# A change to a kernel

A Trainium2 kernel in Tile for eight cores. Each change is traced through the code before it is run; then its result is given, and at the end why.

## The inputs

From the reference program:

~~~python
D_MODEL = 1024
BATCH = 1
SEQ = 128
DEPTH = 1
DEC_BATCH = 1
DEC_SEQ = 256
PAST_LEN = 128
GRID_W = 64
N_HEADS = 8
HEAD_DIM = 64
V_DIM = 2 * HEAD_DIM
AXIS_DIM = HEAD_DIM // 2
ROPE_THETA = 10000.0
N_FOURIER_GROUPS = 4
FOURIER_GROUP = D_MODEL // N_FOURIER_GROUPS
D_FF = 2816
N_EXPERTS = 8
TOP_K = 2
Q_BLOCK = 128
EPS = 1e-6
SUBLN_EPS = 1e-5
N_MOD = 6
LAMBDA_INIT_0 = 0.8 - 0.6 * math.exp(-0.3 * 0)
kernel_name = "hybrid_diffattn_fnet_prefix_diffusion_step"
F32 = jnp.float32
_drawn_inputs = setup_float32
def setup_float32(seed: int = 0) -> dict:
    key = jax.random.key(0)
    ks = iter(jax.random.split(key, 40))
    nrm = lambda shape, s: jax.random.normal(next(ks), shape, F32) * s
    gain = lambda n: 1.0 + 0.02 * jax.random.normal(next(ks), (n,), F32)
    d = D_MODEL
    inv_d = d ** -0.5
    return {
        "x_prompt": nrm((BATCH, SEQ, d), 1.0),
        "x_sample": nrm((DEC_BATCH, DEC_SEQ, d), 1.0),
        "c": nrm((DEC_BATCH, d), 1.0),
        "cache_k_0": nrm((DEC_BATCH, PAST_LEN, N_HEADS, 2 * HEAD_DIM), 1.0),
        "cache_v_0": nrm((DEC_BATCH, PAST_LEN, N_HEADS, V_DIM), 1.0),
        "c_ctx": nrm((d,), 1.0),
        "ada_w_0": nrm((d, N_MOD * d), 0.5 * inv_d),
        "ada_b_0": nrm((N_MOD * d,), 0.02),
        "norm1_g_0": gain(d),
        "norm2_g_0": gain(d),
        "w_qkv_0": nrm((d, 3 * N_HEADS * 2 * HEAD_DIM), inv_d),
        "lambda_q1_0": nrm((HEAD_DIM,), 0.1),
        "lambda_k1_0": nrm((HEAD_DIM,), 0.1),
        "lambda_q2_0": nrm((HEAD_DIM,), 0.1),
        "lambda_k2_0": nrm((HEAD_DIM,), 0.1),
        "subln_g_0": gain(V_DIM),
        "w_o_0": nrm((N_HEADS * V_DIM, d), inv_d),
        "w_gu_0": nrm((d, 2 * D_FF), inv_d),
        "w_down_0": nrm((D_FF, d), D_FF ** -0.5),
        "ada_w_1": nrm((d, N_MOD * d), 0.5 * inv_d),
        "ada_b_1": nrm((N_MOD * d,), 0.02),
        "norm1_g_1": gain(d),
        "norm2_g_1": gain(d),
        "w_fourier_1": nrm((d, d), inv_d),
        "w_router_1": nrm((d, N_EXPERTS), inv_d),
        "w_gu_e_1": nrm((N_EXPERTS, d, 2 * D_FF), inv_d),
        "w_down_e_1": nrm((N_EXPERTS, D_FF, d), D_FF ** -0.5),
        "final_norm_g": gain(d),
    }
def setup_float32(seed=0):
    import zlib
    import numpy as np
    out = dict(_drawn_inputs(seed))
    spreads = {}
    factors = {'norm1_g_0': 3.117,
     'norm2_g_0': 5.082,
     'lambda_k1_0': 3.571,
     'lambda_q2_0': 3.299,
     'lambda_k2_0': 4.447,
     'subln_g_0': 8.0,
     'norm1_g_1': 52.994,
     'norm2_g_1': 8.987,
     'final_norm_g': 9.599,
     'cache_k_0': 8.0,
     'cache_v_0': 8.0}
    for name, (base, spread) in spreads.items():
        noise = np.random.default_rng([zlib.crc32(name.encode()), seed]).standard_normal(out[name].shape)
        drawn = base * np.exp(spread * noise) if base else spread * noise
        out[name] = __import__('jax').numpy.asarray(drawn.astype(out[name].dtype))
    for name, factor in factors.items():
        out[name] = (out[name] * factor).astype(out[name].dtype)
    return out
def setup_inputs():
    return {k: jnp.asarray(v).astype(jnp.bfloat16) for k, v in setup_float32(0).items()}
~~~

## The kernel

This version passes the check below. Parts that the changes do not touch are left out, as marked.

~~~python
import math
import numpy as np
import concourse.bass as bass
from concourse import mybir
BF = mybir.dt.bfloat16
F32 = mybir.dt.float32
F16 = mybir.dt.float16
U32 = mybir.dt.uint32
I32 = mybir.dt.int32
AF = mybir.ActivationFunctionType
ALU = mybir.AluOpType
AX = mybir.AxisListType
# ... lines 13 to 30 left out
def _tables():
    rows = 4
    row = np.repeat(np.arange(rows), 64).astype(np.float64)
    col = np.tile(np.arange(64), rows).astype(np.float64)
# ... lines 35 to 61 left out
def kernel(tc, ins, outs):
    nc = tc.nc
    V, S, G, T = nc.vector, nc.scalar, nc.gpsimd, nc.tensor
    h16_np, f32_np = _tables()
    h16_d = nc.inline_tensor(h16_np, name="tab16")
    f32_d = nc.inline_tensor(f32_np, name="tab32")
    pid = nc.partition_id()
    with tc.sbuf_pool(name="sb", bufs=1) as pool, tc.psum_pool(name="pp", bufs=8) as pp:
        PAR = {mybir.EngineType.PE, mybir.EngineType.Activation, mybir.EngineType.DVE}
# ... lines 71 to 77 stand in the diff
                "sel5": "Y2", "e0r": "Y8", "lgr": "Y8"}
        def sb(shape, dt, name):
            tag = TAGS.get(name, name)
            return pool.tile(shape, dt, name=name, tag=tag)
        def scr(name, dt=F32):
            return pool.tile([128, 384 if dt == F32 else 768], dt, name=name, tag="f384", bufs=7)
        def ps(name):
            return pp.tile([128, 512], F32, name=name, tag="ps")
        def ps16(name):
            return pp.tile([128, 1024], F16, name=name, tag="ps")
        def psb(name):
            return pp.tile([128, 1024], BF, name=name, tag="ps")
# ... lines 90 to 95 left out
        def warm(n, gate=None, cols=512):
            p = ps("warm")
            lhs = wz[:, 0:128] if gate is None else gate
            for _ in range(n):
                T.matmul(p[:, 0:cols], lhs, wz[:, 0:cols], start=True, stop=True)
# ... lines 101 to 109 left out
        ada_sb = sb([128, 12288], BF, "ada")
        ada0, ada1 = ada_sb[:, 0:6144], ada_sb[:, 6144:12288]
# ... lines 112 to 130 left out
        I32T, O32 = tf[:, 0:128], tf[:, 128:256]
# ... lines 132 to 134 left out
        rope = [pool.tile([128, 512], F32, name=f"rope{t}", tag="sgm", bufs=2) for t in range(2)]
# ... lines 136 to 145 left out
        def load_small(anchor):
            def go_(o, i):
                after(nc.gpsimd.dma_start(out=o, in_=i), anchor)
            for i, nm in enumerate(("lambda_q1_0", "lambda_k1_0", "lambda_q2_0", "lambda_k2_0")):
                go_(lamv[:, i, :], ins[nm][:].rearrange("(o f) -> o f", o=1).broadcast_to([128, 64]))
# ... lines 151 to 164 left out
        wgu = sb([128, 8, 704], BF, "wgu")
# ... lines 166 to 169 left out
        def load(o, i, anchor):
            after(nc.sync.dma_start(out=o, in_=i), anchor)
        def load_base(anchor):
            load(wo[:], ins["w_o_0"][:, :].rearrange("(k p) n -> p k n", p=128), anchor)
            for h in range(3):
                load(ada1[:, 2048 * h:2048 * h + 2048], ins["ada_w_1"][:, 2048 * h:2048 * h + 2048], anchor)
            load(th2[:], h16_d[:, 256:2310], anchor)
            for j in range(2):
                load(wf[:, j, :, :], wfr[:, j], anchor)
            for u in range(2):
                for h in range(2):
                    load(wgu[:, 4 * h:4 * h + 4, 352 * u:352 * u + 352], wgr[:, 4 * h:4 * h + 4, bass.ds(pid * 352 + 2816 * u, 352)], anchor)
            load(wd[:, 0:2, :], ins["w_down_0"][0:256, :].rearrange("(k p) n -> p k n", p=128), anchor)
            load(wd[0:96, 2, :], ins["w_down_0"][256:352, :], anchor)
# ... lines 184 to 190 left out
        def load_experts(n, anchor):
            for _ in range(n):
# ... lines 193 to 195 left out
                if isinstance(p, int):
                    if p in (0, 12, 18):
                        h = (0, 12, 18).index(p)
                        wedt.append(sb([128, (12, 6, 4)[h], 1024], BF, ("wedA", "wedB", "wedC")[h]))
                    base = 0 if p < 12 else 12 if p < 18 else 18
                    load(wedt[-1][:, p - base:p - base + 2], edr[:, p:p + 2], anchor)
                else:
                    g, u, k = p
                    lo, hi = 512 * g, min(512 * g + 512, 2816)
                    if g >= len(weg):
                        weg.append(sb([128, 8, 2, hi - lo], BF, f"weg{g}"))
                    load(weg[g][:, 4 * k:4 * k + 4, u, :], egr[:, 4 * k:4 * k + 4, 2816 * u + lo:2816 * u + hi], anchor)
        def exchange(moves):
            with tc.collective(replica_groups=GROUPS, shared_outs=[m[0] for m in moves], sems=len(moves)) as cc:
                for sem, (dst, src, kind, pat) in zip(cc.sems, moves):
                    inc = cc.remote_dma_broadcast_einops(dst, src, remote_sem=sem, **{kind: pat})
                    cc.wait_inc(sem, inc, acquire=[dst])
        def gather(dst, src):
            return (dst, src, "repeat", "R p f -> S p R f")
        def alltoall(dst, src):
            return (dst, src, "rearrange", "R p S f -> S p R f")
        def rsqrt(out, in_):
            n = in_.shape[1]
            G.tensor_tensor(out=out, in0=in_, in1=nhalf[:, 0:n], op=ALU.pow)
        ec = sb([128, 2], F32, "ec")
        S.activation(ec[:], cT[:], AF.Exp, scale=-1.0)
        V.tensor_scalar(out=ec[:], in0=ec[:], scalar1=1.0, scalar2=None, op0=ALU.add)
        V.reciprocal(ec[:], ec[:])
        sc32 = sb([128, 2], F32, "sc32")
        V.tensor_tensor(out=sc32[:], in0=ec[:], in1=cT[:], op=ALU.mult)
        s4 = sb([128, 2, 2], F16, "s4")
        V.tensor_copy(s4[:, :, 0], sc32[:])
        V.tensor_tensor(out=s4[:, :, 1], in0=sc32[:], in1=s4[:, :, 0], op=ALU.subtract)
        def ada(wt, cols, pt, base):
            for n, c0 in enumerate(cols):
                T.matmul(pt[:, base + 4 * n:base + 4 * n + 4], wt[:, c0:c0 + 128], s4[:].rearrange("p c h -> p (c h)"), start=True, stop=True)
        warm(12)
        pa = ps("pa")
        ada(ada0, [128 * i for i in range(16)], pa, 0)
        e0s = sb([128, 32], F32, "e0s")
        anchor_e0 = V.tensor_reduce(out=e0s[:], in_=pa[:, 0:64].rearrange("p (n h) -> p n h", h=2), op=ALU.add, axis=AX.X)
# ... lines 237 to 242 left out
        for h in range(4):
# ... lines 244 to 247 left out
            dst = xTb[:, 2 * h:2 * h + 2, :].rearrange("p j n -> p (j n)")
            if h % 2:
                S.copy(dst, px[:, 0:768])
            else:
                V.tensor_copy(dst, px[:, 0:768])
# ... lines 253 to 258 left out
        V.tensor_reduce(out=m0[:].rearrange("p a b c -> p (a b c)"), in_=e0r[:].rearrange("p r f -> p f r"), op=ALU.add, axis=AX.X)
        V.tensor_tensor(out=m0[:].rearrange("p a b c -> p (a b) c"), in0=m0[:].rearrange("p a b c -> p (a b) c"),
                        in1=bT1[:, 0:16].unsqueeze(2).broadcast_to([128, 16, 2]), op=ALU.add)
        a1 = sb([128, 8, 2], F32, "a1")
        V.scalar_tensor_tensor(out=a1[:], in0=m0[:, 1], scalar=1.0, in1=bT1[:, 48:56].unsqueeze(2).broadcast_to([128, 8, 2]), op0=ALU.add, op1=ALU.mult)
        sh4 = sb([128, 8, 2, 2], F16, "sh4")
        V.tensor_copy(sh4[:, :, :, 0], m0[:, 0])
        V.tensor_tensor(out=sh4[:, :, :, 1], in0=m0[:, 0], in1=sh4[:, :, :, 0], op=ALU.subtract)
        hh = sb([128, 8, 384], F16, "hh")
        hl = sb([128, 8, 384], F16, "hl")
        pq = [ps(f"pq{t}") for t in range(3)]
        psw0 = ps("psw0")
        wqf = wqkv[:].rearrange("p k t n -> p k (t n)")
        def qkv(j, t):
            T.matmul(pq[t][:, 0:384], hh[:, j, 128 * t:128 * t + 128], wqf[:, j, :], start=(j == 0), stop=False, skip_group_check=True)
            return T.matmul(pq[t][:, 0:256], hl[:, j, 128 * t:128 * t + 128], wqf[:, j, 0:256], start=False, stop=(j == 7), skip_group_check=True)
        anchor_qkv = None
        for j in range(8):
            for st, lo, hi in STREAMS:
                if j in (2, 6):
                    V.tensor_scalar(out=hh[:, j, lo:hi], in0=xTb[:, j, lo:hi], scalar1=a1[:, j, st:st + 1], scalar2=None, op0=ALU.mult)
                else:
# ... lines 281 to 287 stand in the diff
        load_base(anchor_qkv)
        sq = sb([128, 1024], F32, "sq")
        ss0 = sb([128, 3], F32, "ss0")
        r0 = sb([128, 3], F32, "r0")
        for t in range(3):
            S.activation(sq[:], xt[:, t, :], AF.Square, accum_out=ss0[:, t:t + 1])
        V.tensor_scalar(out=r0[:], in0=ss0[:], scalar1=1.0 / 1024, scalar2=1e-6, op0=ALU.mult, op1=ALU.add)
        rsqrt(r0[:], r0[:])
        xT = pool.tile([128, 384], F32, name="xT", tag="res", bufs=2)
        G.tensor_copy(xT[:], xTb[:, bass.ds(pid, 1), :].rearrange("p o n -> p (o n)"))
# ... lines 298 to 308 left out
        of = sb([128, 3], F32, "of")
# ... lines 310 to 314 left out
        e1r = sb([128, 8, 160], F32, "e1r")
        oT = pool.tile([128, 384], F16, name="oT", tag="s16", bufs=2)
# ... lines 317 to 319 left out
        W = (128, 384, 384)
        order = tc.manual_schedule(engines=PAR)
        order.__enter__()
        pv2 = psb("pv2")
        T.transpose(pv2[:, 0:96], vb[:], IB[0:96, 0:96])
        T.transpose(pv2[:, 128:169], vg[:], IB[0:41, 0:41])
        V.tensor_copy(bT[:], pv2[:, 0:96])
# ... lines 327 to 342 stand in the diff
        def evac_q(t):
            qr[t] = scr("qr")
            V.scalar_tensor_tensor(out=qr[t][:], in0=pq[t][:, 0:384], scalar=r0[:, t:t + 1], in1=sWb[:, min(t, 1), :], op0=ALU.mult, op1=ALU.add)
        def rope_rot(t):
            t1[t], t2 = scr("t1"), scr("t2")
            (G if t == 2 else V).tensor_tensor(out=t1[t][:, 0:256], in0=qr[t][:, 0:256], in1=rope[t - 1][:, 0:256], op=ALU.mult)
            pv4 = qr[t][:, 0:256].rearrange("p (b h f) -> p b h f", h=2, f=16)
# ... lines 350 to 353 left out
            V.tensor_tensor(out=t1[t][:, 0:256], in0=t1[t][:, 0:256], in1=t2[:, 0:256], op=ALU.add)
        pqT, pkT = ps("pqT"), ps("pkT")
        def tr(t, x):
            T.transpose(pqT[:, 128 * t:128 * t + 128], x[:, 0:128], I32T)
            T.transpose(pkT[:, 128 * t:128 * t + 128], x[:, 128:256], I32T)
        sps = {}
        def scores(t):
            for m in range(2):
                sps[t, m] = ps("s")[:, 0:W[t]]
# ... lines 363 to 365 left out
        def row_max(t):
            for m in range(2):
                V.tensor_reduce(out=mx[:, t, m:m + 1], in_=sps[t, m], op=ALU.max, axis=AX.X)
            V.tensor_scalar(out=mx[:, t, :], in0=mx[:, t, :], scalar1=-0.125, scalar2=None, op0=ALU.mult)
        ee, at, aT, po = {}, {}, {}, {}
        def exps(t):
            for m in range(2):
                ee[t, m] = scr("ee")
                S.activation(ee[t, m][:, 0:W[t]], sps[t, m], AF.Exp, bias=mx[:, t, m:m + 1], scale=0.125, accum_out=su[:, t, m:m + 1])
        def mix(t):
            V.reciprocal(c0[:, t, :], su[:, t, :])
            V.scalar_tensor_tensor(out=ra[:, t:t + 1], in0=su[:, t, 0:1], scalar=c0[:, t, 1:2], in1=nlam[:], op0=ALU.mult, op1=ALU.mult)
            at[t] = pool.tile([128, 384], F16, name="at", tag="at", bufs=2)
            V.scalar_tensor_tensor(out=at[t][:, 0:W[t]], in0=ee[t, 1][:, 0:W[t]], scalar=ra[:, t:t + 1], in1=ee[t, 0][:, 0:W[t]], op0=ALU.mult, op1=ALU.add)
        def at_transpose(t):
            pat = ps16("pat")
            for b in range(W[t] // 128):
                T.transpose(pat[:, 128 * b:128 * b + 128], at[t][:, 128 * b:128 * b + 128], I16)
            aT[t] = pool.tile([128, 384], F16, name="aT", tag="aT", bufs=2)
            S.copy(aT[t][:, 0:W[t]], pat[:, 0:W[t]])
        def av(t):
            po[t] = ps("po")
            vs = [v16[:, 0, :]] if t == 0 else [v16[:, 1, :], v16[:, 2, :], vc[:]]
            for b in range(len(vs)):
                T.matmul(po[t][:, 0:128], aT[t][:, 128 * b:128 * b + 128], vs[b], start=(b == 0), stop=(b == len(vs) - 1))
        def square(t):
            osq = scr("osq")
            S.activation(osq[:, 0:128], po[t][:, 0:128], AF.Square, scale=c0[:, t, 0:1], accum_out=orr[:, t:t + 1])
# ... lines 394 to 397 left out
        S.copy(qT[:, 0:128], pqT[:, 0:128])
        S.copy(kT[:, 0:128], pkT[:, 0:128])
        evac_q(1)
        rope_rot(1)
        pb2 = ps("pb2")
        ada(ada0, [128 * i for i in range(16, 32)], pb2, 0)
        scores(0)
        ada(ada0, [128 * i for i in range(32, 48)], pb2, 64)
        tr(1, t1[1])
        S.copy(kT[:, 384:512], pkc[:, 0:128])
        S.copy(v16[:, 0, :], qr[0][:, 256:384])
        S.copy(kv[:], qr[0][:, 128:384])
        S.copy(v16[:, 1, :], qr[1][:, 256:384])
        evac_q(2)
# ... lines 412 to 426 stand in the diff
        exps(0)
        row_max(1)
        exps(1)
        row_max(2)
# ... lines 431 to 448 stand in the diff
        warm(6, aT[2][:, 0:128])
        poT = ps16("poT")
        on = sb([128, 3, 128], F16, "on")
        for t in range(3):
            if t == 1:
                S.mul(on[:, t, :], po[t][:, 0:128], of[:, t:t + 1])
            else:
# ... lines 456 to 458 left out
        V.tensor_scalar(out=oT[:], in0=poT[:, 0:384], scalar1=gT[:, 40:41], scalar2=None, op0=ALU.mult)
        oR = sb([128, 8, 384], F16, "oR")
        exchange([gather(oR[:], oT[:])])
        sil = sb([128, 1], F32, "sil")
        S.activation(sil[:], on[:, 1, 0:1], AF.Silu)
        wcs = sb([128, 4, 2, 2, 128], F16, "wcs")
        for it in range(2):
            for k, tab in enumerate((C256, S256)):
                pw = ps("pw")
# ... lines 468 to 474 stand in the diff
            V.tensor_reduce(out=f, in_=e1r[:, :, r0_:r0_ + 16 * n].rearrange("p r f -> p f r"), op=ALU.add, axis=AX.X)
            f = md[:].rearrange("p a b c -> p (a b) c")
            V.tensor_tensor(out=f, in0=f, in1=bT[:, b0:b0 + 8 * n].unsqueeze(2).broadcast_to([128, 8 * n, 2]), op=ALU.add)
            mo = sb([128, n, 2], F32, name + "o")
            V.tensor_copy(mo[:], md[:, :, bass.ds(pid, 1), :].rearrange("p a o c -> p a (o c)"))
            return md, mo
        go = sb([128, 4], F32, "go")
# ... lines 482 to 484 left out
        sh16 = sb([128, 3, 8, 2], F16, "sh16")
        def scale_own(i, mo, n):
            V.tensor_scalar(out=ao[:, i, :], in0=mo[:, n, :], scalar1=1.0, scalar2=go[:, i:i + 1], op0=ALU.add, op1=ALU.mult)
        G1_0, G2_0 = mo0[:, 0], mo0[:, 3]
        scale_own(0, mo0, 2)
        V.tensor_copy(sh16[:, 0], md0[:, 1])
        def residual(name, psum, x, g):
            y = pool.tile([128, 384], F32, name=name, tag="res", bufs=2)
# ... lines 493 to 498 stand in the diff
        x2 = residual("x2", pwo, xT, G1_0)
        def send_norm(name, x, a, filler):
            xs = pool.tile([128, 384], F16, name=name + "s", tag="s16", bufs=2)
            for st, lo, hi in STREAMS:
                S.mul(xs[:, lo:hi], x[:, lo:hi], a[:, st:st + 1])
            xr = sb([128, 8, 384], F16, name + "r")
            x_sq = scr(name + "q")
            V.tensor_tensor(out=x_sq[:], in0=x[:], in1=x[:], op=ALU.mult)
            pss = ps(name + "p")
# ... lines 508 to 511 left out
            sr = sb([128, 8, 3], F32, name + "t")
            exchange([gather(xr[:], xs[:]), gather(sr[:], so[:])])
            filler(xs[:, 256:384])
            ssum = sb([128, 3], F32, name + "u")
            V.tensor_reduce(out=ssum[:], in_=sr[:].rearrange("p r t -> p t r"), op=ALU.add, axis=AX.X)
            V.tensor_scalar(out=ssum[:], in0=ssum[:], scalar1=1.0 / 1024, scalar2=1e-6, op0=ALU.mult, op1=ALU.add)
            r = sb([128, 3], F32, name + "v")
            rsqrt(r[:], ssum[:])
# ... lines 520 to 542 stand in the diff
        G1_1, G2_1 = mo1[:, 2], mo1[:, 5]
        hid = sb([128, 3, 384], F16, "hid")
        rb2 = None
        anchor_ffn = None
        for f, (f0, f1) in enumerate(FF):
            w = f1 - f0
            pg = []
            for u in range(2):
                p = ps("pgu")
                for k in range(8):
                    m = T.matmul(p[0:w, 0:384], wgu[:, k, 352 * u + f0:352 * u + f1], xr2[:, k, :], start=(k == 0), stop=(k == 7))
# ... lines 554 to 559 stand in the diff
                    rb2 = sb([128, 384], F32, "rb2")
                    S.copy(rb2[:], pb[:, 0:384])
            tg, tu, sg = scr("tg"), scr("tu"), scr("sg")
            V.tensor_tensor(out=tg[0:w, :], in0=pg[0][0:w, 0:384], in1=rb2[0:w, :], op=ALU.mult)
            V.tensor_tensor(out=tu[0:w, :], in0=pg[1][0:w, 0:384], in1=rb2[0:w, :], op=ALU.mult)
            for st, lo, hi in STREAMS:
                S.activation(sg[0:w, lo:hi], tg[0:w, lo:hi], AF.Silu, bias=sw[0:w, 2 * f, st:st + 1])
                V.scalar_tensor_tensor(out=hid[0:w, f, lo:hi], in0=tu[0:w, lo:hi], scalar=sw[0:w, 2 * f + 1, st:st + 1], in1=sg[0:w, lo:hi], op0=ALU.add, op1=ALU.mult)
        load_experts(6, anchor_ffn)
        kv2 = sb([128, 256], BF, "kv2")
        after(G.tensor_copy(kv2[:], kv[:]), anchor_ffn)
        kvr = sb([128, 8, 256], BF, "kvr")
        exchange([gather(kvr[:], kv2[:])])
        dn = sb([128, 8, 384], F16, "dn")
# ... lines 574 to 577 left out
        def evac(c):
            down(c, 2)
            if c % 2:
                S.copy(dn[:, c, :], pd[c][:, 0:384])
            else:
                V.tensor_copy(dn[:, c, :], pd[c][:, 0:384])
        for c in range(5):
            pd[c] = ps("pdn")
# ... lines 586 to 589 left out
        for c in range(5, 8):
            pd[c] = ps("pdn")
# ... lines 592 to 595 left out
        exchange([alltoall(dr[:], dn[:])])
        rows = sb([128, 7, 128], F32, "rows")
        vecs = (G1_1[:, 0:1], G1_1[:, 1:2], ao[:, 2, 0:1], ao[:, 2, 1:2], G2_1[:, 0:1], G2_1[:, 1:2], go[:, 3:4])
        for lo, hi in ((0, 4), (4, 7)):
            pr = ps("pr")
            for i in range(lo, hi):
                T.matmul(pr[:, 128 * (i - lo):128 * (i - lo) + 128], vecs[i].broadcast_to([128, 128]), I32T, start=True, stop=True, skip_group_check=True)
            S.copy(rows[:, lo:hi].rearrange("p n f -> p (n f)"), pr[:, 0:128 * (hi - lo)])
        ga = sb([128, 2, 128], F32, "ga")
        V.tensor_tensor(out=ga[:], in0=rows[:, 0:2], in1=rows[:, 2:4], op=ALU.mult)
        shg = sb([128, 2], F32, "shg")
        psh = ps("psh")
        for k in range(8):
            T.matmul(psh[:, 0:2], wcs[:, k // 2, k % 2, 0, :], sh16[:, 1, k, :], start=(k == 0), stop=(k == 7))
        V.tensor_tensor(out=shg[:], in0=psh[:, 0:2], in1=G1_1, op=ALU.mult)
        wr32 = sb([128, 8, 8], F32, "wr32")
        V.tensor_copy(wr32[:], wr[:])
        wra = sb([128, 2, 8], F32, "wra")
        for st in range(2):
            V.tensor_scalar(out=wra[:, st, :], in0=wro[:], scalar1=ao[:, 2, st:st + 1], scalar2=None, op0=ALU.mult)
        pz = ps("pz")
        for k in range(8):
            T.matmul(pz[0:2, 0:8], md1[:, 3, k, :], wr32[:, k, :], start=(k == 0), stop=(k == 7))
        zs = sb([2, 8], F32, "zs")
        V.tensor_copy(zs[:], pz[0:2, 0:8])
# ... lines 621 to 627 stand in the diff
            m = T.matmul(pds[:, 0:384], I16, dr[:, j, :], start=(j == 0), stop=(j == 7))
            anchor_e4 = anchor_e4 or m
        x3 = residual("x3", pds, x2, G2_0)
        load_experts(1, anchor_e4)
        x3f = scr("x3f")
# ... lines 633 to 639 stand in the diff
            if 1 in parts:
                V.tensor_tensor(out=out[:, 128:384].rearrange("p (t f) -> p t f", t=2), in0=a[:, 128:384].rearrange("p (t f) -> p t f", t=2),
                                in1=i[:, 1].unsqueeze(1).broadcast_to([128, 2, 128]), op=ALU.mult)
        def fill_fourier(gate):
            S.copy(x3f[:], x3[:])
            for st, lo, L in ((0, 0, 128), (1, 128, 256)):
                V.scalar_tensor_tensor(out=x3f[:, lo:lo + 1], in0=shg[:, st:st + 1], scalar=math.sqrt(L / 256.0), in1=x3[:, lo:lo + 1], op0=ALU.mult, op1=ALU.add)
            warm(4, gate)
            ptm = ps("ptm")
            for t in range(3):
# ... lines 650 to 656 stand in the diff
        V.tensor_scalar(out=r3s[:, 1:3], in0=r3[:, 1:3], scalar1=1.0 / 256, scalar2=None, op0=ALU.mult)
        ab = sb([128, 3, 256], F16, "ab")
        anchor_mix = None
        def feat(t):
            nonlocal anchor_mix
            p = ps("pab")
            for k in range(8):
                m = T.matmul(p[:, 0:256], xr3[:, k, 128 * t:128 * t + 128], wcs[:, k // 2, k % 2].rearrange("p c n -> p (c n)"), start=(k == 0), stop=(k == 7))
# ... lines 665 to 667 left out
            else:
                S.mul(ab[:, t, :], p[:, 0:256], r3s[:, t:t + 1])
        pmx, pmy, pmt, plg = ps("pmx"), ps("pmy"), ps("pmt"), ps("plg")
        x4 = pool.tile([128, 384], F32, name="x4", tag="res", bufs=2)
        x4q, xkt = scr("x4q"), scr("xkt")
        def logits(t):
            T.matmul(plg[:, 9 * t:9 * t + 8], x4[:, 128 * t:128 * t + 128], wra[:, min(t, 1), :], start=True, stop=True, skip_group_check=True)
            T.matmul(plg[:, 9 * t + 8:9 * t + 9], x4q[:, 128 * t:128 * t + 128], O32[:, 0:1], start=True, stop=True, skip_group_check=True)
# ... lines 676 to 680 left out
        T.matmul(pmt[:, 0:128], C128, ab[:, 0, 0:128], start=True, stop=False, skip_group_check=True)
        T.matmul(pmt[:, 0:128], NS128, ab[:, 0, 128:256], start=False, stop=True, skip_group_check=True)
        feat(2)
        V.scalar_tensor_tensor(out=x4[:, 0:128], in0=pmx[:, 0:128], scalar=G1_1[:, 0:1], in1=x3f[:, 0:128], op0=ALU.mult, op1=ALU.add)
# ... lines 685 to 688 left out
        for o in range(2):
            for i, (t, k) in enumerate(KT):
                T.matmul(pmt[:, 128 + 128 * o:256 + 128 * o], (NS256 if k else C256)[:, t - 1, 128 * o:128 * o + 128], ab[:, t, 128 * k:128 * k + 128], start=(i == 0), stop=(i == 3), skip_group_check=True)
        logits(0)
        V.scalar_tensor_tensor(out=x4[:, 128:384], in0=pmy[:, 0:256], scalar=G1_1[:, 1:2], in1=x3f[:, 128:384], op0=ALU.mult, op1=ALU.add)
# ... lines 694 to 698 left out
        S.copy(lgo[:], plg[:, 0:27])
        xk = pool.tile([128, 384], F16, name="xk", tag="s16", bufs=2)
        V.tensor_tensor(out=xk[:], in0=xkt[:], in1=x3ta[:, 0:384], op=ALU.add)
        xkr = sb([128, 8, 384], F16, "xkr")
        lgr = sb([128, 8, 27], F32, "lgr")
        exchange([gather(lgr[:], lgo[:]), gather(xkr[:], xk[:])])
        pz2 = ps("pz2")
        T.matmul(pz2[:, 0:24], O32[0:2, :], zd[:].rearrange("p s e -> p (s e)"), start=True, stop=True)
        S.copy(swr[:].rearrange("p s e -> p (s e)"), pz2[:, 0:24])
# ... lines 708 to 714 stand in the diff
        warm(8, xk[:, 256:384])
        load_experts(99, anchor_x4)
        nc.sync.dma_start(out=outs[2][0], in_=kvr[:, :, 0:128])
        nc.sync.dma_start(out=outs[3][0], in_=kvr[:, :, 128:256])
        lg0 = sb([128, 3, 9], F32, "lg0")
        V.tensor_reduce(out=lg0[:].rearrange("p t e -> p (t e)"), in_=lgr[:].rearrange("p r f -> p f r"), op=ALU.add, axis=AX.X)
        r4 = sb([128, 3], F32, "r4")
        V.tensor_scalar(out=r4[:], in0=lg0[:, :, 8], scalar1=1.0 / 1024, scalar2=1e-6, op0=ALU.mult, op1=ALU.add)
        rsqrt(r4[:], r4[:])
        warm(7, xkr[:, 7, 0:128])
# ... lines 725 to 727 left out
        V.tensor_tensor(out=lg[:], in0=lg0[:, :, 0:8], in1=r4[:].unsqueeze(2).broadcast_to([128, 3, 8]), op=ALU.mult)
        V.tensor_tensor(out=lg[:], in0=lg[:], in1=swr[:], op=ALU.add)
# ... lines 730 to 737 left out
        V.tensor_tensor(out=k0[:], in0=IOTA8, in1=tif[:, :, 0:1].broadcast_to([128, 3, 8]), op=ALU.is_equal)
        V.tensor_tensor(out=k1[:], in0=IOTA8, in1=tif[:, :, 1:2].broadcast_to([128, 3, 8]), op=ALU.is_equal)
        mk = sb([128, 3, 8], F16, "mk")
        V.tensor_tensor(out=mk[:], in0=k0[:], in1=k1[:], op=ALU.add)
        ppos = ps("ppos")
        mkf = mk[:].rearrange("p t e -> p (t e)")
        T.matmul(ppos[:, 0:24], U16, mkf, start=True, stop=False, skip_group_check=True)
        T.matmul(ppos[:, 8:24], O16, mkf[:, 0:16], start=False, stop=False, skip_group_check=True)
        T.matmul(ppos[:, 16:24], O16, mkf[:, 0:8], start=False, stop=True, skip_group_check=True)
        pnt = ps("pnt")
        for t in range(3):
            T.matmul(pnt[:, 0:8], O16, mkf[:, 8 * t:8 * t + 8], start=(t == 0), stop=(t == 2))
        warm(3, xkr[:, 7, 0:128])
        pos = sb([128, 3, 8], F32, "pos")
        V.scalar_tensor_tensor(out=pos[:].rearrange("p t e -> p (t e)"), in0=ppos[:, 0:24], scalar=1.0, in1=mkf, op0=ALU.add, op1=ALU.mult)
        V.tensor_scalar(out=pos[:], in0=pos[:], scalar1=-1.0, scalar2=None, op0=ALU.add)
        poso = sb([128, 3], F32, "poso")
        V.tensor_copy(poso[:], pos[:, :, bass.ds(pid, 1)].rearrange("p t o -> p (t o)"))
        def gate_weights():
            zz = sb([128, 3], F32, "zz")
            V.tensor_tensor(out=zz[:], in0=top[:, :, 1], in1=top[:, :, 0], op=ALU.subtract)
            G.tensor_tensor(out=zz[:], in0=etab[:, 0:3], in1=zz[:], op=ALU.pow)
            gt = sb([128, 2, 3], F32, "gt")
            V.tensor_scalar(out=gt[:, 0, :], in0=zz[:], scalar1=1.0, scalar2=None, op0=ALU.add)
            V.reciprocal(gt[:, 0, :], gt[:, 0, :])
            V.tensor_tensor(out=gt[:, 1, :], in0=zz[:], in1=gt[:, 0, :], op=ALU.mult)
            gates = sb([128, 3, 8], F32, "gates")
            V.tensor_tensor(out=gates[:], in0=k0[:], in1=gt[:, 0, :].unsqueeze(2).broadcast_to([128, 3, 8]), op=ALU.mult)
            gk = sb([128, 3, 8], F32, "gk")
# ... lines 767 to 779 stand in the diff
                V.tensor_scalar(out=po_[:], in0=poso[:], scalar1=-128.0 * b, scalar2=None, op0=ALU.add)
                V.tensor_scalar(out=pa_[:], in0=pos[:], scalar1=-128.0 * b, scalar2=None, op0=ALU.add)
            selr = pool.tile([128, 3, 128], F16, name="selr", tag="aT", bufs=2)
            sel1 = pool.tile([128, 3, 128], F16, name="sel1", tag="aT", bufs=2)
            for t in range(3):
                V.tensor_scalar(out=selr[:, t, :], in0=IOTA, scalar1=po_[:, t:t + 1], scalar2=r4[:, t:t + 1], op0=ALU.is_equal, op1=ALU.mult)
            for t in range(3):
                V.tensor_scalar(out=sel1[:, t, :], in0=IOTA, scalar1=po_[:, t:t + 1], scalar2=None, op0=ALU.is_equal)
# ... lines 788 to 795 stand in the diff
                for k in range(4):
                    j = 4 * q + k
                    o = phg[q][:, 128 * k:128 * k + 128]
                    for t in range(3):
                        T.matmul(o, xkr[:, j, 128 * t:128 * t + 128], selr[:, t, :], start=(t == 0), stop=False, skip_group_check=True)
# ... lines 801 to 817 stand in the diff
                tiles = list(range(4 * g, min(4 * g + 4, 22)))
                pgt = ps("pgt")
                put = ps("put")
                for u, p in ((0, pgt), (1, put)):
                    blocks = [(0, 8)]
                    if g == 0 and u == 0:
                        blocks = [(0, 8)]
                    for k0_, k1_ in blocks:
                        for n, f in enumerate(tiles):
                            for k in range(k0_, k1_):
                                T.matmul(p[:, 128 * n:128 * n + 128], weg[g][:, k, u, 128 * n:128 * n + 128], hg[:, k, :], start=(k == 0), stop=(k == 7), skip_group_check=True)
                wn = 128 * len(tiles)
                sgm = pool.tile([128, 512], F32, name="sgm", tag="sgm", bufs=2)
# ... lines 831 to 837 stand in the diff
            py = [ps("py0"), ps("py1")]
# ... lines 839 to 851 stand in the diff
                if e % 2:
                    V.tensor_copy(cw[:, e, :], p[:, 0:384])
                else:
                    S.copy(cw[:, e, :], p[:, 0:384])
            pc = ps("pc")
            for t in range(3):
                for e in range(8):
                    T.matmul(pc[:, 128 * t:128 * t + 128], cw[:, e, 128 * t:128 * t + 128], yr[:, e, :], start=(e == 0), stop=(e == 7), skip_group_check=True)
            return pc
        pc = expert(0)
# ... lines 862 to 874 stand in the diff
                for t in range(3):
                    c = slice(128 * t, 128 * t + 128)
                    V.tensor_tensor(out=xb[:, c], in0=pcb[:, c], in1=rows[:, 4 + min(t, 1)], op=ALU.mult)
                    V.tensor_tensor(out=x5[:, c], in0=x5[:, c], in1=xb[:, c], op=ALU.add)
        order = tc.manual_schedule(engines=PAR)
        order.__enter__()
# ... lines 881 to 887 stand in the diff
        r5 = sb([128, 3], F32, "r5")
        V.tensor_reduce(out=r5[:], in_=fsr[:].rearrange("p r t -> p t r"), op=ALU.add, axis=AX.X)
        V.tensor_scalar(out=r5[:], in0=r5[:], scalar1=1.0 / 1024, scalar2=1e-6, op0=ALU.mult, op1=ALU.add)
        rsqrt(r5[:], r5[:])
# ... lines 892 to 900 stand in the diff
~~~

## The check

Each version is built for the chip and then run in the instruction-level simulator with its race detector on. The run must end, and the outputs must be finite and agree with the reference within bounds. A version can fail by a data race, a semaphore race, a deadlock, NaN or inf, wrong values, a read of memory that it has not written, or a refusal by the build. The simulator fills memory that was never written with NaN and refuses most reads of bytes that still belong to an earlier tile. Tile gives a tile its slot at its first write; tiles of one tag take their slots in the order in which the code first writes them, while other ready work may be reordered; a deadlock over slots is found when the kernel is built.

## Change 1, to the kernel above

~~~diff
--- before.py
+++ after.py
@@ -71,7 +71,7 @@
         TAGS = {"ada": "W1", "wedA": "W1", "xTb": "W2", "wedB": "W2", "wqkv": "W3", "kvr": "W3", "wedC": "W3",
                 "xt": "X1", "oR": "X1", "dr": "X1", "xkr": "X1", "yb": "X1",
                 "hh": "X2", "n2r": "X2", "n3r": "X2", "hd": "X2",
-                "hl": "X3", "e1r": "X3", "dn": "X3", "cw": "X3", "fr": "X3",
+                "hl": "X3", "e1r": "X3", "dn": "X3", "cw": "X3", "fr": "X2",
                 "wgu": "G4", "weg4": "G4", "wd": "G5", "weg5": "G5", "sq": "weg0", "lamv": "weg1", "lp": "weg2",
                 "sWb": "Y2", "wcs": "Y2", "qT": "Y3", "rb2": "Y3", "ab": "Y3", "selt": "Y6", "yr": "Y6", "wf": "Y6", "sw0": "weg3",
                 "wo": "Y7", "hg": "Y7", "kT": "Y4", "hid": "Y4", "yo": "Y4",
@@ -281,7 +281,6 @@
                     S.mul(hh[:, j, lo:hi], xTb[:, j, lo:hi], a1[:, j, st:st + 1])
             for st, lo, hi in STREAMS:
                 V.scalar_tensor_tensor(out=hl[:, j, lo:hi], in0=xTb[:, j, lo:hi], scalar=a1[:, j, st:st + 1], in1=hh[:, j, lo:hi], op0=ALU.mult, op1=ALU.subtract)
-            T.matmul(psw0[0:4, 0:384], sh4[:, j].rearrange("p c h -> p (c h)"), wqf[:, j, :], start=(j == 0), stop=(j == 7), skip_group_check=True)
             for t in (0, 1):
                 last = qkv(j, t)
             anchor_qkv = anchor_qkv or last
@@ -327,16 +326,18 @@
         V.tensor_copy(gT[:], pv2[:, 128:169])
         V.tensor_tensor(out=lp[:], in0=lamv[:, 0:4:2, :], in1=lamv[:, 1:4:2, :], op=ALU.mult)
         V.tensor_reduce(out=ls[:], in_=lp[:], op=ALU.add, axis=AX.X)
+        for j in range(8):
+            T.matmul(psw0[0:4, 0:384], sh4[:, j].rearrange("p c h -> p (c h)"), wqf[:, j, :], start=(j == 0), stop=(j == 7), skip_group_check=True)
         S.copy(sw0[:, 0, :], psw0[0:4, 0:384])
         V.tensor_tensor(out=sw0[:, 1, :], in0=psw0[0:4, 0:384], in1=sw0[:, 0, :], op=ALU.subtract)
-        for j in range(4):
+        for j in range(5):
             qkv(j, 2)
         swb = [ps(f"swb{c}") for c in range(2)]
         for c in range(2):
             for h in range(2):
                 T.matmul(swb[c][:, 0:384], SEL[:, c, :], sw0[:, h, :], start=(h == 0), stop=(h == 1))
             S.copy(sWb[:, c, :], swb[c][:, 0:384])
-        for j in range(4, 8):
+        for j in range(5, 8):
             qkv(j, 2)
         qr = [None] * 3
         t1 = [None] * 3
@@ -412,15 +413,16 @@
         rope_rot(2)
         S.copy(v16[:, 2, :], qr[2][:, 256:384])
         S.activation(le[:], ls[:], AF.Exp)
-        ada(ada1, [128 * i for i in range(24)], pb2, 128)
+        ada(ada1, [128 * i for i in range(12)], pb2, 128)
+        warm(4)
         tr(2, t1[2])
         V.tensor_copy(qT[:, 128:384], pqT[:, 128:384])
         S.copy(kT[:, 128:384], pkT[:, 128:384])
-        ada(ada1, [128 * i for i in range(24, 36)], pb2, 224)
+        ada(ada1, [128 * i for i in range(12, 24)], pb2, 176)
         scores(1)
         anchor_sc = scores(2)
         load_experts(2, anchor_sc)
-        ada(ada1, [128 * i for i in range(36, 48)], pb2, 272)
+        ada(ada1, [128 * i for i in range(24, 48)], pb2, 224)
         row_max(0)
         V.tensor_tensor(out=nlam[:], in0=le[:, 1:2], in1=le[:, 0:1], op=ALU.subtract)
         V.tensor_scalar(out=nlam[:], in0=nlam[:], scalar1=-0.2, scalar2=None, op0=ALU.add)
@@ -431,18 +433,18 @@
         exps(2)
         mix(1)
         at_transpose(1)
+        av(1)
+        square(1)
+        mix(2)
+        at_transpose(2)
         mix(0)
-        at_transpose(0)
-        av(1)
         V.tensor_reduce(out=e1s[:], in_=pb2[:, 0:320].rearrange("p (n h) -> p n h", h=2), op=ALU.add, axis=AX.X)
         exchange([gather(e1r[:], e1s[:])])
-        square(1)
-        mix(2)
+        av(2)
+        square(2)
+        at_transpose(0)
         av(0)
         square(0)
-        at_transpose(2)
-        av(2)
-        square(2)
         V.tensor_scalar(out=orr[:], in0=orr[:], scalar1=1.0 / 128, scalar2=1e-5, op0=ALU.mult, op1=ALU.add)
         rsqrt(orr[:], orr[:])
         V.scalar_tensor_tensor(out=of[:], in0=orr[:], scalar=0.8, in1=c0[:, :, 0], op0=ALU.mult, op1=ALU.mult)
@@ -468,7 +470,10 @@
                 for jt in range(2):
                     T.matmul(pw[:], tab[:, jt, 128 * it:128 * it + 128], wf[:, jt].rearrange("p g n -> p (g n)"), start=(jt == 0), stop=(jt == 1))
                 S.copy(wcs[:, :, it, k, :], pw[:].rearrange("p (g n) -> p g n", g=4))
-        warm(4, oT[:, 256:384])
+        psw = [ps("psw0"), ps("psw1")]
+        def ffn_shift(u):
+            for k in range(8):
+                T.matmul(psw[u][0:2, 0:352], sh16[:, 0, k, :], wgu[:, k, 352 * u:352 * u + 352], start=(k == 0), stop=(k == 7))
         def mods(name, r0_, n, b0):
             md = sb([128, n, 8, 2], F32, name)
             f = md[:].rearrange("p a b c -> p (a b c)")
@@ -493,6 +498,7 @@
             for st, lo, hi in STREAMS:
                 V.scalar_tensor_tensor(out=y[:, lo:hi], in0=psum[:, lo:hi], scalar=g[:, st:st + 1], in1=x[:, lo:hi], op0=ALU.mult, op1=ALU.add)
             return y
+        ffn_shift(0)
         pwo = ps("pwo")
         for j in range(8):
             T.matmul(pwo[:, 0:384], wo[:, j, :], oR[:, j, :], start=(j == 0), stop=(j == 7))
@@ -520,23 +526,24 @@
             return xr, r
         sw = sb([128, 6, 2], F32, "sw")
         md1 = mo1 = None
+        swt = []
         def fill_ffn(gate):
             nonlocal md1, mo1
-            psw = [ps("psw0"), ps("psw1")]
-            pst = ps("pst")
-            for u in range(2):
-                for k in range(8):
-                    T.matmul(psw[u][0:2, 0:352], sh16[:, 0, k, :], wgu[:, k, 352 * u:352 * u + 352], start=(k == 0), stop=(k == 7))
+            ffn_shift(1)
+            warm(4, gate)
             md1, mo1 = mods("md1", 64, 6, 48)
             scale_own(1, mo1, 1)
             scale_own(2, mo1, 4)
             V.tensor_copy(sh16[:, 1], md1[:, 0])
             V.tensor_copy(sh16[:, 2], md1[:, 3])
             for u in range(2):
-                swt = scr("swt")
-                S.copy(swt[0:2, 0:352], psw[u][0:2, 0:352])
+                swt.append(scr("swt"))
+                S.copy(swt[u][0:2, 0:352], psw[u][0:2, 0:352])
+        def ffn_shift_columns():
+            pst = ps("pst")
+            for u in range(2):
                 for f, (f0, f1) in enumerate(FF):
-                    T.transpose(pst[0:f1 - f0, 4 * f + 2 * u:4 * f + 2 * u + 2], swt[0:2, f0:f1], I32T[0:2, 0:2])
+                    T.transpose(pst[0:f1 - f0, 4 * f + 2 * u:4 * f + 2 * u + 2], swt[u][0:2, f0:f1], I32T[0:2, 0:2])
             for f, (f0, f1) in enumerate(FF):
                 S.copy(sw[0:f1 - f0, 2 * f:2 * f + 2, :].rearrange("p a b -> p (a b)"), pst[0:f1 - f0, 4 * f:4 * f + 4])
         xr2, r2 = send_norm("n2", x2, ao[:, 0], fill_ffn)
@@ -554,6 +561,7 @@
                     anchor_ffn = anchor_ffn or m
                 pg.append(p)
                 if f == 0 and u == 0:
+                    ffn_shift_columns()
                     pb = ps("rb2p")
                     for t in range(3):
                         T.matmul(pb[:, 128 * t:128 * t + 128], r2[:, t:t + 1].broadcast_to([128, 128]), I32T, start=True, stop=True, skip_group_check=True)
@@ -621,7 +629,7 @@
         zd = sb([2, 3, 8], F32, "zd")
         for t in range(3):
             V.tensor_scalar(out=zd[:, t, :], in0=zs[:], scalar1=I32T[0:2, min(t, 1):min(t, 1) + 1], scalar2=None, op0=ALU.mult)
-        warm(5)
+        warm(3)
         pds = ps("pds")
         anchor_e4 = None
         for j in range(8):
@@ -633,7 +641,10 @@
         x3tm = pool.tile([128, 512], F32, name="x3tm", tag="sgm", bufs=2)
         x3ta = pool.tile([128, 512], F32, name="x3ta", tag="sgm", bufs=2)
         swr = sb([128, 3, 8], F32, "swr")
-        srow = sb([2, 8, 128], F16, "srow")
+        srow = sb([128, 8, 128], F16, "srow")
+        ind = sb([128, 128], F16, "ind")
+        G.memset(srow[:], 0.0)
+        G.memset(ind[:], 0.0)
         def rowmul(out, a, i, parts=(0, 1)):
             if 0 in parts:
                 V.tensor_tensor(out=out[:, 0:128], in0=a[:, 0:128], in1=i[:, 0], op=ALU.mult)
@@ -650,7 +661,7 @@
                 T.transpose(ptm[:, 128 * t:128 * t + 128], x3f[:, 128 * t:128 * t + 128], I32T)
             S.copy(x3tm[:, 0:384], ptm[:, 0:384])
             rowmul(x3ta, x3tm, rows[:, 2:4])
-            warm(4)
+            warm(2)
         xr3, r3 = send_norm("n3", x3, ao[:, 1], fill_fourier)
         r3s = sb([128, 3], F32, "r3s")
         V.tensor_scalar(out=r3s[:, 0:1], in0=r3[:, 0:1], scalar1=1.0 / math.sqrt(128 * 256), scalar2=None, op0=ALU.mult)
@@ -708,7 +719,7 @@
         psr = ps16("psr")
         for k in range(8):
             T.transpose(psr[0:2, 128 * k:128 * k + 128], sh16[:, 2, k, :], I16)
-        S.copy(srow[:].rearrange("p k f -> p (k f)"), psr[0:2, 0:1024])
+        S.copy(srow[0:2].rearrange("p k f -> p (k f)"), psr[0:2, 0:1024])
         x4t = pool.tile([128, 384], F32, name="x4t", tag="res", bufs=2)
         rowmul(x4t, pmt, rows[:, 0:2])
         anchor_x4 = V.tensor_tensor(out=x4t[:], in0=x4t[:], in1=x3tm[:, 0:384], op=ALU.add)
@@ -767,13 +778,11 @@
             V.tensor_tensor(out=gk[:], in0=k1[:], in1=gt[:, 1, :].unsqueeze(2).broadcast_to([128, 3, 8]), op=ALU.mult)
             V.tensor_tensor(out=gates[:], in0=gates[:], in1=gk[:], op=ALU.add)
             return gates
-        gates = None
+        gates = n_most = None
         nmax = sb([128, 1], F32, "nmax")
         nmaxi = sb([128, 1], I32, "nmaxi")
-        V.tensor_reduce(out=nmax[:], in_=pnt[:, 0:8], op=ALU.max, axis=AX.X)
-        V.tensor_copy(nmaxi[:], nmax[:])
         def expert(b):
-            nonlocal gates
+            nonlocal gates, n_most
             po_, pa_ = poso, pos
             if b:
                 po_, pa_ = sb([128, 3], F32, "posb"), sb([128, 3, 8], F32, "posc")
@@ -788,8 +797,7 @@
             pin = ps("pin")
             for t in range(3):
                 T.matmul(pin[0:2, 0:128], TSTR[:, t, :], sel1[:, t, :], start=(t == 0), stop=(t == 2))
-            ind = sb([2, 128], F16, "ind")
-            V.tensor_copy(ind[:], pin[0:2, 0:128])
+            V.tensor_copy(ind[0:2, :], pin[0:2, 0:128])
             hg = sb([128, 8, 128], F16, "hg")
             phg = [ps("phg0"), ps("phg1")]
             for q in range(2):
@@ -801,17 +809,20 @@
                     T.matmul(o, srow[:, j, :], ind[:], start=False, stop=True, skip_group_check=True)
                 dst = hg[:, 4 * q:4 * q + 4, :].rearrange("p k s -> p (k s)")
                 if q:
-                    V.tensor_copy(dst, phg[q][:])
+                    V.tensor_copy(dst[:, 0:256], phg[q][:, 0:256])
+                    S.copy(dst[:, 256:512], phg[q][:, 256:512])
                 else:
                     S.copy(dst, phg[q][:])
             if gates is None:
                 gates = gate_weights()
+                V.tensor_reduce(out=nmax[:], in_=pnt[:, 0:8], op=ALU.max, axis=AX.X)
+                V.tensor_copy(nmaxi[:], nmax[:])
             hd = sb([128, 22, 128], F16, "hd")
             cw = sb([128, 8, 384], F16, "cw")
             sel5 = sb([128, 5, 3, 128], F16, "sel5")
             sels = []
             def combine_select(e):
-                sels.append(sel5[:, e] if e < 5 else pool.tile([128, 3, 128], F16, name="selg", tag="at", bufs=2))
+                sels.append(sel5[:, e] if e < 5 else pool.tile([128, 3, 128], F16, name="selg", tag="at" if e < 7 else "s16", bufs=2))
                 for t in range(3):
                     V.tensor_scalar(out=sels[e][:, t, :], in0=IOTA, scalar1=pa_[:, t, e:e + 1], scalar2=gates[:, t, e:e + 1], op0=ALU.is_equal, op1=ALU.mult)
             for g in range(6):
@@ -831,7 +842,6 @@
                 S.activation(sgm[:, 0:wn], pgt[:, 0:wn], AF.Silu)
                 if 1 <= g < 5:
                     combine_select(len(sels))
-                if 1 <= g < 4:
                     combine_select(len(sels))
                 V.tensor_tensor(out=hd[:, tiles[0]:tiles[-1] + 1, :].rearrange("p f s -> p (f s)"), in0=put[:, 0:wn], in1=sgm[:, 0:wn], op=ALU.mult)
             yo = sb([128, 8, 128], F16, "yo")
@@ -839,13 +849,13 @@
             for f in range(22):
                 for q in range(2):
                     T.matmul(py[q][:], hd[:, f, :], wed(f)[:, 512 * q:512 * q + 512], start=(f == 0), stop=(f == 21))
+                if f == 3 and b == 0:
+                    n_most = nc.values_load(nmaxi[0:1, 0:1], min_val=0, max_val=384)
             S.copy(yo[:, 0:4, :].rearrange("p k s -> p (k s)"), py[0][:])
             V.tensor_copy(yo[:, 4:8, :].rearrange("p k s -> p (k s)"), py[1][:])
             yr = sb([128, 8, 128], F16, "yr")
             exchange([alltoall(yr[:], yo[:])])
             for e in range(8):
-                if e == 7:
-                    combine_select(7)
                 p = ps16("pcw")
                 for t in range(3):
                     T.transpose(p[:, 128 * t:128 * t + 128], sels[e][:, t, :], I16)
@@ -862,13 +872,14 @@
         x5, x5q = pool.tile([128, 384], F32, name="x5", tag="res", bufs=2), scr("x5q")
         fso = sb([128, 3], F32, "fso")
         fo = pool.tile([128, 384], F16, name="fo", tag="s16", bufs=2)
-        for t in range(3):
-            c = slice(128 * t, 128 * t + 128)
-            V.tensor_tensor(out=x5[:, c], in0=pc[:, c], in1=rows[:, 4 + min(t, 1)], op=ALU.mult)
-            V.tensor_tensor(out=x5[:, c], in0=x5[:, c], in1=x4t[:, c], op=ALU.add)
+        c = slice(0, 256)
+        V.tensor_tensor(out=x5[:, c].rearrange("p (t f) -> p t f", t=2), in0=pc[:, c].rearrange("p (t f) -> p t f", t=2), in1=rows[:, 4:6], op=ALU.mult)
+        V.tensor_tensor(out=x5[:, c], in0=x5[:, c], in1=x4t[:, c], op=ALU.add)
+        c = slice(256, 384)
+        V.tensor_tensor(out=x5[:, c], in0=pc[:, c], in1=rows[:, 5], op=ALU.mult)
+        V.tensor_tensor(out=x5[:, c], in0=x5[:, c], in1=x4t[:, c], op=ALU.add)
         order.__exit__(None, None, None)
-        load = nc.values_load(nmaxi[0:1, 0:1], min_val=0, max_val=384)
-        with tc.If(load > 128):
+        with tc.If(n_most > 128):
             for b in (1, 2):
                 pcb = expert(b)
                 xb = scr("xb")
@@ -881,7 +892,7 @@
         for t in range(3):
             c = slice(128 * t, 128 * t + 128)
             S.activation(x5q[:, c], x5[:, c], AF.Square, accum_out=fso[:, t:t + 1])
-            V.tensor_tensor(out=fo[:, c], in0=x5[:, c], in1=rows[:, 6], op=ALU.mult)
+        V.tensor_tensor(out=fo[:].rearrange("p (t f) -> p t f", t=3), in0=x5[:].rearrange("p (t f) -> p t f", t=3), in1=rows[:, 6:7].broadcast_to([128, 3, 128]), op=ALU.mult)
         fr = sb([128, 8, 3, 128], F16, "fr")
         fsr = sb([128, 8, 3], F32, "fsr")
         exchange([gather(fsr[:], fso[:]), gather(fr[:].rearrange("p r t f -> p r (t f)"), fo[:])])
@@ -892,9 +903,8 @@
         yb = sb([128, 3, 8, 128], BF, "yb")
         for t in range(3):
             dst = outs[0][0] if t == 0 else outs[1][0, 128 * (t - 1):128 * t]
-            h = 8 if t < 2 else 5
+            h = 5
             V.tensor_scalar(out=yb[:, t, 0:h], in0=fr[:, 0:h, t, :], scalar1=r5[:, t:t + 1], scalar2=None, op0=ALU.mult)
-            if h < 8:
-                S.mul(yb[:, t, h:8], fr[:, h:8, t, :], r5[:, t:t + 1])
-            (nc.scalar if t == 1 else nc.sync).dma_start(out=dst, in_=yb[:, t].rearrange("p r f -> p (r f)"))
+            S.mul(yb[:, t, h:8], fr[:, h:8, t, :], r5[:, t:t + 1])
+            nc.sync.dma_start(out=dst, in_=yb[:, t].rearrange("p r f -> p (r f)"))
         order.__exit__(None, None, None)
~~~

### Trace

1. Hunks in diff order.
 - TAGS: `fr` moves from X3 to X2.
 - Prologue: the `psw0` matmul leaves the j loop and becomes its own loop after `ls`; the `qkv(j, 2)` split is now 5/3.
 - Attention: ada1 column groups are 12/12/24 with bases 128/176/224, plus `warm(4)`; the order becomes 1, 2, 0 for `at`/`aT`/`po`.
 - `ffn_shift` is split out: half 0 runs before `pwo`, half 1 in the filler. `swt` becomes a list and the transposes move to `ffn_shift_columns`.
 - `srow` and `ind` get 128 partitions and a GpSimd memset; `warm` counts change.
 - `nmax`/`nmaxi` move into `expert`; `values_load` moves to f == 3.
 - The q=1 evacuation is split over two engines; selector 7 takes tag s16 and is built at g=4.
 - x5, fo and yb are regrouped; all output DMAs are on sync.

2. `fr` in X2. The occupants are hh, n2r, n3r, hd, fr. Per partition hh is 8·384·2 = 6144 bytes, hd 22·128·2 = 5632, fr 8·3·128·2 = 6144, so the slot does not grow. The last reader of hd is `T.matmul(py[q][:], hd[:, f, :], ...)` at f = 21, including the copies in the If. Its bytes feed yo, yr and pc, and pc feeds x5 and then `fo`. So hd is finished before `fo` exists on this core. Could a faster peer land `fr` early? Every peer's `fo` needs this core's yo, sent only after those reads. In the If case the same holds for the last block. The slot is dead before any peer can send.

3. The `psw0` loop. `start=(j == 0)` and `stop=(j == 7)` are intact, and nothing else writes its bank between them. `sh4` and `wqf` are written before, and W3's next occupants (wedC, kvr) must wait for the wqkv reads. Banks at `swb`: pq0, pq1, pq2, psw0, pv2, swb0, swb1 are seven, with pv2 freed by the copies to bT and gT, and psw0 by the `sw0` subtraction. psw0 is now held for a shorter time than before. The 5/3 split covers j = 0..4 and 5..7, all eight; `pq[2]` starts at j = 0 and stops at j = 7.

4. ada1 columns. Each block writes 4 columns: 12 blocks from 128 end at 176, 12 from 176 end at 224, 24 from 224 end at 320. ada0's second part filled 0 to 127. The reduction reads `pb2[:, 0:320]`, and every column is written, block i at 128 + 4i. `load_experts(2, anchor_sc)` precedes the last ada reads; could wedA overwrite W1? It is another tile of that tag and gets the slot only after the reads of `ada`, so it waits.

5. Does `warm(4)` find a bank? Live there: pqT, pkT, two score banks of t=0 and pb2, so warm is the sixth visible tile. Later, scores(1) and scores(2) add four to two plus pb2, seven in all, once `V.tensor_copy(qT...)` and `S.copy(kT...)` free pqT and pkT. Warm's bank has only PE writes to finish. Lines 363 to 365 are left out.

6. Attention reorder, tags of two buffers. `at`: at[1], at[2], then at[0] in at[1]'s slot, whose reader `at_transpose(1)` is already earlier on PE. `aT`: aT[1], aT[2], then aT[0] in aT[1]'s slot, read by `av(1)`, also earlier. The later `warm(6, aT[2][:, 0:128])` still finds aT[2] in the other slot. `f384`: at `square(1)` ee[0] and ee[2] are live, four tiles, and osq makes five of seven. `square(0)` reads `c0[:, 0, 0:1]`, written by `mix(0)` above it; `square(2)` likewise follows `mix(2)`. All three orr columns precede the `orr` scaling. No wait points backwards.

7. `ffn_shift(0)` reads `sh16[:, 0]`, written by `V.tensor_copy(sh16[:, 0], md0[:, 1])` just above, and wgu. psw[0], pwo, the norm bank, psw[1] and warm make five banks. The gate is `xs[:, 256:384]`, [128, 128] fp16, the kind of operand `warm` takes elsewhere.
 `swt[u]` is written in the filler, before `ffn_shift_columns` at f=0, u=0. There, columns 4f+2u and 4f+2u+1 of pst go to `sw[0:w, 2f+u, :]`; for f=2, u=1 these are columns 10 and 11, plane 5. The first `sw` read, the Silu bias, comes after that call, which happens once. Two swt, tg, tu, sg are five scratch slots.

8. `srow` and `ind`. Contraction is now over 128 partitions. The memsets cover all of both; `S.copy(srow[0:2]...)` and `V.tensor_copy(ind[0:2, :], ...)` fill rows 0 and 1. Rows 2 to 127 are 0 times 0. GpSimd is outside PAR, so could its memset land after the copy? Both write one tile, and Tile tracks write-after-write across engines, so the memset is first. In blocks 1 and 2 only rows 0 and 1 are rewritten, and the zeros remain. Sizes per partition are unchanged at 2048 and 256 bytes, because a short tile reserves its bytes on all partitions.

9. The split evacuation: `V.tensor_copy(dst[:, 0:256], phg[q][:, 0:256])` beside `S.copy(dst[:, 256:512], phg[q][:, 256:512])`. The Trainium skill says in its PSUM page that two engines in one bank and quadrant collide even on disjoint columns and even when both only read. Is anything between them? Both access one tile, and Tile serializes any same-bank pair of two engines within a tensor, so they run one after the other. The hg halves together cover 0 to 511.

10. `nmax` now reads pnt after the phg copies. Banks: pnt, pin, phg0, phg1 and a few that drain; fewer than eight. `V.tensor_copy(nmaxi[:], nmax[:])` precedes all g loops in DVE order, so the load at f == 3 on PE depends only on older DVE work. The value exists after block 0 (`f == 3 and b == 0`), declared nonlocal, and `tc.If(n_most > 128)` reads it. Each engine holds its own value; nothing rewrites nmaxi. No printed line forbids the load inside the manual order.

11. Selectors. g=1 builds 0, 1; g=2 builds 2, 3; g=3 builds 4, 5; g=4 builds 6, 7. All eight exist before the e loop. 5 and 6 fill the two `at` slots. 7 takes s16: the sequence oT, n2s, n3s, xk, selg gives it n3s's slot, whose exchange is long done. The size is 768 bytes in both shapes. In the If, two more selg tiles each follow finished readers; fo is first written after the If and needs only a released slot.

12. Tail. Columns 0:256 pair with `rows[:, 4:6]`, 256:384 with `rows[:, 5]`, the same as 4 + min(t, 1). `rows[:, 6:7]` is [128, 1, 128], broadcast to [128, 3, 128], matching fo. Only pc is in PSUM, one such input per instruction. yb ranks 0:5 come from DVE and 5:8 from ScalarE for each t, and one sync DMA reads all eight after both.

13. Weighing. Nothing followed led to a fault: counts, banks and tags close. The riskiest new access is the two-engine read of phg[1], closed by the same-bank serialization of step 9. What remains open is the left-out lines and the early register load in the manual order. The forecast is a pass.

Verdict before the run: it passes the check (chance of passing: 84 in 100).

### Result

The version passed the check.

## Why change 1 passed

A near version deadlocked:

~~~text
concourse.bass_interp.DeadlockException: Deadlock detected!
Tile pin_1847 (needed by I-1834, BassTileConditionalBlock from kernel.py::873) is waiting for a slot of tag 'ps' of pool 'pp' (bufs=8); only 1 of that tag's slots is held (by pc_1808), but this control-flow block can't start until as many are free as its body uses.
If the tiles on a line above must be live at the same time, raise bufs= for their tag or give some of them another tag.
Core 0, ins I-3027, InstTensorTensor from kernel.py::887 deadlocked waiting for instruction I-3015, InstTensorTensor from kernel.py::879 to start in instruction I-3027
[cut]
~~~

From that version to this one:

~~~diff
--- before.py
+++ after.py
@@ -870,4 +870,13 @@
             return pc
         pc = expert(0)
+        x5, x5q = pool.tile([128, 384], F32, name="x5", tag="res", bufs=2), scr("x5q")
+        fso = sb([128, 3], F32, "fso")
+        fo = pool.tile([128, 384], F16, name="fo", tag="s16", bufs=2)
+        c = slice(0, 256)
+        V.tensor_tensor(out=x5[:, c].rearrange("p (t f) -> p t f", t=2), in0=pc[:, c].rearrange("p (t f) -> p t f", t=2), in1=rows[:, 4:6], op=ALU.mult)
+        V.tensor_tensor(out=x5[:, c], in0=x5[:, c], in1=x4t[:, c], op=ALU.add)
+        c = slice(256, 384)
+        V.tensor_tensor(out=x5[:, c], in0=pc[:, c], in1=rows[:, 5], op=ALU.mult)
+        V.tensor_tensor(out=x5[:, c], in0=x5[:, c], in1=x4t[:, c], op=ALU.add)
         order.__exit__(None, None, None)
         with tc.If(n_most > 128):
@@ -878,16 +887,7 @@
                     c = slice(128 * t, 128 * t + 128)
                     V.tensor_tensor(out=xb[:, c], in0=pcb[:, c], in1=rows[:, 4 + min(t, 1)], op=ALU.mult)
-                    V.tensor_tensor(out=x4t[:, c], in0=x4t[:, c], in1=xb[:, c], op=ALU.add)
+                    V.tensor_tensor(out=x5[:, c], in0=x5[:, c], in1=xb[:, c], op=ALU.add)
         order = tc.manual_schedule(engines=PAR)
         order.__enter__()
-        x5, x5q = scr("x5"), scr("x5q")
-        fso = sb([128, 3], F32, "fso")
-        fo = pool.tile([128, 384], F16, name="fo", tag="s16", bufs=2)
-        c = slice(0, 256)
-        V.tensor_tensor(out=x5[:, c].rearrange("p (t f) -> p t f", t=2), in0=pc[:, c].rearrange("p (t f) -> p t f", t=2), in1=rows[:, 4:6], op=ALU.mult)
-        V.tensor_tensor(out=x5[:, c], in0=x5[:, c], in1=x4t[:, c], op=ALU.add)
-        c = slice(256, 384)
-        V.tensor_tensor(out=x5[:, c], in0=pc[:, c], in1=rows[:, 5], op=ALU.mult)
-        V.tensor_tensor(out=x5[:, c], in0=x5[:, c], in1=x4t[:, c], op=ALU.add)
         for t in range(3):
             c = slice(128 * t, 128 * t + 128)
~~~

The easiest place to break is `with tc.If(n_most > 128):`. Its body calls `expert(b)`, which draws banks from the tag `ps` (`bufs=8`), the same tag that holds `pc`. The rule comes from the message: the block "can't start until as many are free as its body uses". It names `pc` as the only holder, so the single bank of `pc` was already too much.

What keeps it right is that both multiplications with `in0=pc[:, c]`, over columns 0:256 and 256:384, stand before `order.__exit__` and the If. They are the last reads of `pc`, so its bank can be released. The running sum then lives in SBUF as `x5` (tag `res`), and each extra block adds to it with `V.tensor_tensor(out=x5[:, c], in0=x5[:, c], in1=xb[:, c], op=ALU.add)`.

In the near version those multiplications followed the If, and the If added into `x4t`. By position, I-3027 is the first post-If multiplication reading `pc`, and I-3015 is the multiplication into `xb` inside the If. I-3027 waits for I-3015, whose block waits for a `ps` slot, while `pc` stays held until its readers run. That closes the cycle. The kernel before the change also read `pc` ahead of the If; the change only regroups those reads.

On a chip. No chip run of this version is shown, and a pass in the simulator leaves that open.

The trace in hindsight. The deciding hazard was not examined: no step counts `ps` slots at the If. Step 12 treats `pc` only as an operand ("Only pc is in PSUM, one such input per instruction"), and step 11 follows `at` and `s16` into the If but not `ps`. The forecast therefore came out right without the reason that separates this version from the deadlocked one.

The column, byte and selector numbers recount correctly.

Steps 3 and 5 count banks beside left-out lines. Step 10 accepts the early load because "No printed line forbids the load inside the manual order", which is the absence of a rule. The pass settles that the build and simulator accept that load and the slots. Whether the If body was executed is not shown.

To carry over. When work moves across a `tc.If` whose body draws from a PSUM tag, check which tiles of that tag still have a reader after the If; one such tile can keep the block from ever starting.
